# A change to a kernel

A Trainium2 kernel in raw Bass. Each change is traced through the code before it is run; then its result is given, and at the end why.

## The inputs

From the reference program:

~~~python
D_MODEL = 1024
BATCH = 1
SEQ = 512
DEPTH = 2
DEC_BATCH = 8
DEC_SEQ = 4
PAST_LEN = 256
PAGE_SIZE = 128
M_HEADS = 4
M_WIDTH = D_MODEL // 2
M_HEAD_DIM = M_WIDTH // M_HEADS
M_CONV = 4
M_CHUNK = 64
HEAD_DIM = 64
N_WIDTH = D_MODEL // 2
N_HEADS = N_WIDTH // HEAD_DIM
N_KV = 2
KV_W = N_KV * HEAD_DIM
CMP_STRIDE = 16
CMP_LEN = 2 * CMP_STRIDE
CMP_HID = 128
SEL_BLOCK = 64
SEL_TOP = 16
WINDOW = 512
Q_BLOCK = 128
ROT_DIM = HEAD_DIM // 4
ROPE_THETA = 500000.0
D_FF = -(-8 * D_MODEL // (3 * 256)) * 256
EPS = 1e-6
NEG = -1e30
TINY = 1e-30
FORCE_SCORE = 1e9
SPLIT_SIZES = (M_WIDTH, M_WIDTH, M_WIDTH, M_HEADS, M_HEADS, N_WIDTH, 6 * KV_W, 3 * N_HEADS, D_MODEL, D_MODEL)
IN_WIDTH = sum(SPLIT_SIZES)
kernel_name = 'hybrid_mlstm_nsa_decoder_step'
~~~

The reference program's inputs, by name, type and shape:

~~~text
x_prompt: float32 [1, 512, 1024]
x_sample: float32 [8, 4, 1024]
cache_kv_pages: float32 [2, 20, 128, 4, 2, 64]
page_table: int32 [8, 2]
cache_win: float32 [2, 8, 256, 2, 2, 64]
state_mlstm_C: float32 [2, 8, 4, 128, 128]
state_mlstm_n: float32 [2, 8, 4, 128]
state_mlstm_m: float32 [2, 8, 4]
state_mlstm_conv: float32 [2, 8, 3, 512]
norm1_g: float32 [2, 1024]
w_in: float32 [2, 1024, 4896]
b_gates: float32 [2, 8]
conv_w: float32 [2, 4, 512]
conv_b: float32 [2, 512]
w_mq: float32 [2, 4, 128, 128]
w_mk: float32 [2, 4, 128, 128]
mlstm_norm_g: float32 [2, 512]
cmp_pe_k: float32 [2, 32, 64]
cmp_pe_v: float32 [2, 32, 64]
cmp_w1_k: float32 [2, 32, 64, 128]
cmp_w2_k: float32 [2, 128, 64]
cmp_w1_v: float32 [2, 32, 64, 128]
cmp_w2_v: float32 [2, 128, 64]
w_branch_a: float32 [2, 512, 1024]
w_branch_b: float32 [2, 512, 1024]
w_out: float32 [2, 1024, 1024]
norm2_g: float32 [2, 1024]
w_ffn_up: float32 [2, 1024, 5632]
w_ffn_down: float32 [2, 2816, 1024]
final_norm_g: float32 [1024]
~~~

## The kernel

This version passes the check below. Parts that the changes do not touch are left out, as marked.

~~~python
import itertools
from contextlib import ExitStack
import numpy as np
import concourse.bass as bass
from concourse import mybir
ALU = mybir.AluOpType
ACT = mybir.ActivationFunctionType
F32 = mybir.dt.float32
I32 = mybir.dt.int32
F32R = mybir.dt.float32r
AX = mybir.AxisListType
P = 128
DEPTH, D, SEQ, DECB, DECT, PAST, PAGE = 2, 1024, 512, 8, 4, 256, 128
KC = D // P
NS = DECB * DECT
N = SEQ + NS
NHALF = N // 2
MH, MD = 4, 128
NH, NKV, HD = 8, 2, 64
R = NH // NKV
CONV = 4
STRIDE, CLEN, HID = 16, 32, 128
NFF = 2816 // P
# ... lines 24 to 32 left out
UW = (CONV - 1) + SEQ + DECB * (CONV - 1 + DECT)
NFH = NFF // 2
K_ORDER = (2, 3, 0, 1)
QK_TAIL = [("k", 2), ("rope", 0), ("k", 3), ("rope", 4), ("rope", 1), ("rope", 5), ("k", 0), ("mn", 0), ("rope", 2), ("rope", 3), ("k", 1)]
ROPE_ORDER = [n for kind, n in QK_TAIL if kind == "rope"]
UNITS = ([("u", m) for m in range(4)] + [("kv", n) for n in range(3)] + [("v", n) for n in range(4)]
         + [("o", m) for m in range(4)] + [("q", m) for m in range(4)] + [("k", m) for m in K_ORDER]
         + [("w1", n) for n in range(8)]
         + [("ga", m) for m in range(KC)] + [(w, m) for m in range(KC) for w in ("gb", "ab")]
         + [("out", m) for m in range(KC)]
         + [u for f in range(2) for u in
            [(w, m) for m in range(f * NFH, (f + 1) * NFH) for w in ("fg", "fu")] + [("dn", n) for n in range(f * NFH, (f + 1) * NFH)]])
# ... lines 45 to 51 stand in the diff
          + [("out", m) for m in range(KC)]
          + [g for f in range(2) for g in
             [(w, m) for m in range(f * NFH, (f + 1) * NFH) for w in ("fg", "fu")] + [("dn", f * KC + m) for m in range(KC)]])
GROUPS.insert(GROUPS.index(("fg", 0)) + 1, ("n2", 0))
GROUP = {key: n for n, key in enumerate(GROUPS)}
SPLITS = [key for key in UNITS if key[0] in ("kv", "v", "o", "q", "k", "ga", "gb", "ab", "out", "fg", "fu", "dn")]
SPLIT = {key: n for n, key in enumerate(SPLITS)}
NK = MH * (TT + 1)
HALVES = [(key, a) for key in [(w, m) for w in ("o", "q") for m in range(4)] for a in range(2)]
FILLS = HALVES[:TT] + [("pc", 0)] + HALVES[TT:]
FILL_STEPS = [k for k in range(NK) if k % (TT + 1) < TT or k == TT]
FILL_AT = {k: e for e, k in enumerate(FILL_STEPS)}
FILL = {what: e for e, what in enumerate(FILLS)}
SRING = 3
VSPLIT, OSPLIT = 3, 7
QSPLIT, GSPLIT = OSPLIT + 4, OSPLIT + 12
LSPLIT = GSPLIT + KC
FRESH = [n for at, slots in ((0, 3), (VSPLIT, 2), (OSPLIT, 2), (LSPLIT, SRING)) for n in range(at, at + slots)]
# ... lines 70 to 84 left out
SMALL, SMALL_W = columns([("n1g", KC), ("n2g", KC), ("mng", MH), ("cw", 4 * CONV), ("cb", 4), ("wmq", MH * MD),
# ... lines 86 to 91 left out
MIX, MIX_W = columns([("upad", 4 * UW), ("cT", 4 * N), ("ctmp", 2 * N), ("qm", MH * N), ("km", MH * N),
# ... lines 93 to 96 left out
assert CORE_W <= 4 * UW + 4 * N + 2 * N
# ... lines 98 to 109 left out
MIX_AT = HA_AT + MH * N + R * N
LATE, LATE_W = columns([("before", MIX_AT), ("w", 2 * SRING * UCOLS), ("mh", KC * N), ("ml", KC * N),
                        ("sg", 2 * N), ("mt", 2 * N), ("t", 2 * N)])
AH_AT = LATE["mh"][0]
AL_FIRST = (MIX_AT - HA_AT) // N - 2
AL_REST_AT = AH_AT + NFH * N
# ... lines 116 to 122 stand in the diff
             "mix_stored": 32, "raw_stored": 32, "nsa_stored": 48, "num_copied": 4, "den_read": 4, "num_ready": 4,
             "pn_ready": 1, "sq_ready": 16, "sq_used": 14, "h_ready": 8, "conv_ready": 4, "c_ready": 4, "ln_ready": 1,
             "rows_ready": 1, "wexp_ready": 1, "bc_done": 8, "bc_ready": 8, "ms_done": 20, "gm_ready": 20, "e_ready": 20,
             "st_ready": 20, "nd_done": 20, "head_fin": 4, "qi_ready": 4, "msq_ready": 4, "ha_ready": 4, "vb_ready": 4,
             "cs_done": 4, "c_decayed": 4, "kw_summed": 3, "pc_done": 1, "rope_ready": 6, "hid_ready": 2,
             "cmp_done": 1, "cmp_ready": 1, "qb_ready": 1, "s_done": 38, "max_ready": 38, "exp_done": 38, "weight_ready": 30,
# ... lines 129 to 131 left out
def build_step(nc, xT_in, W_in, small_in, const_in, c0_in, pages_in, table_in, win_in, cwin_in,
               y_out, fm_out, raw_out, knew_out, tm_out, u_out, pC_out, pn_out, m_out, sC_out, oldwin_out, x_kept):
    with ExitStack() as ctx:
        def sb(name, shape, dt=F32):
            return ctx.enter_context(nc.sbuf_tensor(name, shape, dt))
        def sem(name):
            return ctx.enter_context(nc.semaphore(name))
        def since(layer, s, n):
            return layer * PER_LAYER[s.name] + n
        def group(layer, key):
            return layer * len(GROUPS) + GROUP[key]
        def unit_of(layer, key):
            return layer * len(UNITS) + UNIT[key]
# ... lines 145 to 150 left out
        xT = sb("xT", [P, KC, N])
# ... lines 152 to 175 left out
        ring = sb("ring", [P, RING, UCOLS])
# ... lines 177 to 182 left out
        rstd = sb("rstd", [P, N])
# ... lines 184 to 215 left out
        def sml(name, pattern=None, **k):
            return cut(SMALL, name, pattern, small, **k)
        hT = big[:, MIX["qm"][0]:MIX["km"][1]].rearrange("p (k n) -> p k n", k=KC)
        ifg = cut(MIX, "vb")[:, 0:(TT + 1) * 64].rearrange("p (i n) -> p i n", i=TT + 1)
        upad = cut(MIX, "upad", "p (c n) -> p c n", c=4)
# ... lines 221 to 259 left out
        def row(n):
            if n < 4:
                return hbrows[0:MH, n, :]
            return (rstd[0:MH, :], sq[0:MH, 0, :], acc[0:MH, :], sq[0:MH, 1, :])[n - 4]
# ... lines 264 to 267 left out
        squares = (sq[:, 0, :], sq[:, 1, :], rstd[:, :], acc[:, :])
# ... lines 269 to 273 left out
        def pair(q, cols=NHALF, rows=P):
            s = q % 4
            return ps[0:rows, 2 * s:2 * s + 2, 0:cols]
        def bc(ap, shape):
            return ap.to_broadcast(shape)
# ... lines 279 to 282 left out
        cneg = con("cneg", "p (i n) -> p i n", i=TT)
        c01 = con("c01", "p (i n) -> p i n", i=TT)
        nneg = con("nneg", "p (a n) -> p a n", a=2)
        kneg = con("kneg", "p (a n) -> p a n", a=2)
        tsel = con("tsel", "p (a n) -> p a n", a=2)
        unit_landed = [sem(f"unit_landed{s}") for s in range(RING)]
# ... lines 289 to 294 stand in the diff
        small_landed = sem("small_landed")
        scales_landed = sem("scales_landed")
        page_landed = [sem(f"page_landed{i}") for i in range(4)]
        raw_ready = sem("raw_ready")
        page_arranged = sem("page_arranged")
        sel_landed = sem("sel_landed")
# ... lines 301 to 304 left out
        history_ready = sem("history_ready")
# ... lines 306 to 321 left out
        u_stored = sem("u_stored")
# ... lines 323 to 331 left out
        h_ready = sem("h_ready")
# ... lines 333 to 353 left out
        fill_done = sem("fill_done")
        fill_free = sem("fill_free")
        scale_ready = sem("scale_ready")
        scale_done = sem("scale_done")
        o_gated = sem("o_gated")
        q_moved = sem("q_moved")
# ... lines 360 to 384 left out
        x_landed = [ctx.enter_context(nc.semaphore(f"x_landed{k}")) for k in range(KC)]
# ... lines 386 to 466 left out
        def read_out(layer, eng, key):
            q = group(layer, key)
            eng.wait_ge(pair_free[q % 4], q // 4 + 1)
        def unit_used(layer, n, eng):
            kind, m = UNITS[n]
# ... lines 472 to 475 left out
            else:
                eng.wait_ge(pair_done, group(layer, (kind, m)) + 1)
        def split_used(layer, eng, n):
            kind, m = SPLITS[n]
# ... lines 480 to 483 left out
            elif kind in ("o", "q"):
                eng.wait_ge(fill_done, since(layer, fill_done, FILL[SPLITS[n], 1] + 1))
            elif kind != "dn":
                eng.wait_ge(pair_done, group(layer, ("b", m) if kind == "ab" else SPLITS[n]) + 1)
            else:
# ... lines 489 to 491 left out
                else:
                    eng.wait_ge(pair_done, group(layer, ("dn", f * KC + KC - 1)) + 1)
# ... lines 494 to 503 left out
        def late_events():
# ... lines 505 to 509 left out
            for f in range(2):
# ... lines 511 to 516 left out
                for c in range(KC * NFH):
                    if c % 8 == 0:
                        yield "unit", ("dn", f * NFH + c // 8)
                    if c % NFH == NFH - 1:
                        yield "group", ("dn", f * KC + c // NFH)
        def halves_ended(k):
            return [e for e, c in GATE_AT.get(k, []) if c == GATE_PARTS - 1]
        def sync_layer(sp, layer):
            def scales(n):
                sp.dma_start(small[:, 0:SMALL_FIRST], small_in[n][:, 0:SMALL_FIRST]).then_inc(scales_landed, 16)
            def small_rest(n):
                sp.dma_start(small[:, SMALL_FIRST:SMALL_W], small_in[n][:, SMALL_FIRST:SMALL_W]).then_inc(small_landed, 16)
            def unit(n):
                at = layer * len(UNITS) + n
# ... lines 531 to 539 stand in the diff
                    sp.dma_start(const[:, :], const_in).then_inc(const_landed, 16)
                    sp.dma_start(table[:, :], table_in).then_inc(table_landed, 16)
                unit(n)
                if layer + 1 < DEPTH and UNITS[n] == ("fg", NFH):
                    sp.wait_ge(t_ready, since(layer, t_ready, KC))
                    scales(layer + 1)
                    small_rest(layer + 1)
        def gpsimd_layer(pool, layer):
            pool.wait_ge(pair_done, group(layer, ("n1", 0)) + 1)
# ... lines 549 to 554 left out
            pool.wait_ge(small_landed, since(layer, small_landed, 16))
            pool.memset(upad[:, :, 0:CONV - 1], 0.0)
            us = upad[:, :, CONV - 1 + SEQ:UW].rearrange("p c (b t) -> p c b t", b=DECB)
            cs = sml("cs", "p (c b t) -> p c b t", c=4, b=DECB)
            for c in range(4):
                last = pool.tensor_copy(us[:, c, :, 0:CONV - 1], cs[:, c])
            last.then_inc(history_ready, 1)
            pool.wait_ge(history_ready, since(layer, history_ready, 1))
            if layer:
                pool.dma_start(x_kept, xT[:, :, :]).then_inc(x_spilled, 16)
            for m in range(4):
                read_out(layer, pool, ("u", m))
            pool.dma_start(u_out[layer], upad[:, :, SEQ:UW]).then_inc(u_stored, 16)
            pool.wait_ge(rows_ready, since(layer, rows_ready, 1))
            pool.dma_start(m_out[layer], row(M_)).then_inc(mix_stored, 16)
            def values_by_seq(h):
# ... lines 571 to 573 left out
                pool.tensor_tensor(vb[0:NS], bc(v.unsqueeze(1), [NS, DECB, MD]), bc(con("blk")[0:NS, :].unsqueeze(2), [NS, DECB, MD]),
                                   ALU.mult).then_inc(vb_ready, 1)
# ... lines 576 to 587 left out
            for h in range(MH):
                if h == 2:
                    pool.wait_ge(fill_free, since(layer, fill_free, FILL["pc", 0] + 1))
# ... lines 591 to 596 left out
                pool.tensor_tensor(C, C, bc(dec, [P, DECB, MD]), ALU.mult).then_inc(c_decayed, 1)
# ... lines 598 to 622 left out
            last.then_inc(raw_ready, 1)
            for n in range(4, DECB * NPG):
                pool.wait_ge(page_arranged, since(layer, page_arranged, n - 3))
                load_page(n)
            pool.wait_ge(fill_free, since(layer, fill_free, len(FILLS)))
            pool.wait_ge(num_ready, since(layer, num_ready, MH))
            pool.tensor_copy(qT, qtmp).then_inc(q_moved, 1)
            pool.wait_ge(pair_done, group(layer, ("gb", 0)))
# ... lines 631 to 639 left out
            for n in range(DECB * NPG):
                b, j = divmod(n, NPG)
                pool.dma_start(selp[:, b, j, :, :],
                               page_of(n)[:, 2 * PAGE:4 * PAGE].rearrange("p (v s) -> p v s", v=2)).then_inc(sel_landed, 16)
# ... lines 644 to 652 left out
            pool.wait_ge(sel_landed, since(layer, sel_landed, 16 * DECB * NPG))
            if layer:
                pool.wait_ge(x_spilled, 16 * layer)
            for m in range(KC):
                pool.wait_ge(ga_ready, since(layer, ga_ready, m + 1))
                pool.dma_start(xT[:, m, :], x_kept[:, m, :] if layer else xT_in[:, m, :]).then_inc(x_back[m], 16)
        def tensor_layer(pe, layer):
            def landed(key):
                n = unit_of(layer, key)
                pe.wait_ge(unit_landed[n % RING], 16 * (n // RING + 1))
                return ring[:, n % RING, :]
            def begin(key):
                q = group(layer, key)
                if q >= 4:
                    pe.wait_ge(pair_free[q % 4], q // 4)
                return pair(q)
# ... lines 669 to 684 stand in the diff
                    pe.wait_ge(sq_used, since(layer, sq_used, base + KC - 1))
                for a in range(2):
                    mm = pe.matmul(out[:, a, :], ones[:, :], acc[:, a * NHALF:(a + 1) * NHALF], start=True, stop=True)
                mm.then_inc(pair_done, 1)
            def product3(key, unit_key, hi, lo, ready=None):
                n = SPLIT[unit_key]
                pe.wait_ge(wl_ready, since(layer, wl_ready, n + 1))
                out = begin(key)
                for k in range(KC):
                    if ready is not None:
                        pe.wait_ge(ready[0], since(layer, ready[0], ready[1] + k + 1))
                    mm = passes(out, n, k, hi[:, k, :], lo[:, k, :], k == 0, k == KC - 1)
                return mm
            def branch_product(kind, m, hi, lo, first, ready):
                n = SPLIT[("ab", m)]
                pe.wait_ge(wl_ready, since(layer, wl_ready, n + 1))
                out = begin((kind, m))
                for k in range(4):
                    pe.wait_ge(ready, since(layer, ready, k + 1))
                    mm = passes(out, n, first + k, hi[k], lo[:, k, :], k == 0, k == 3)
                return mm
            def passes(out, n, k, hi, lo, first, last):
                wh, wl, _ = split_weights(n)
                for w, x, start, stop in ((wh, hi, first, False), (wh, lo, False, False), (wl, hi, False, last)):
                    for a in range(2):
                        mm = pe.matmul(out[:, a, :], w[:, k * P:(k + 1) * P], x[:, a * NHALF:(a + 1) * NHALF],
                                       start=start, stop=stop)
                return mm
            def all_stored(n):
                pe.wait_ge(stored, since(n, stored, 32))
                pe.wait_ge(u_stored, since(n, u_stored, 16))
                pe.wait_ge(mix_stored, since(n, mix_stored, 32))
# ... lines 717 to 732 stand in the diff
                pe.wait_ge(wl_ready, since(layer, wl_ready, unit + 1))
                wh, wl, _ = split_weights(unit)
                for i in range(TT + 1):
                    if n == 0 and i % 2 == 0:
                        begin((name, i // 2))
# ... lines 738 to 745 left out
                    if n == wide - 1 and (i % 2 or i == TT):
                        mm.then_inc(pair_done, 1)
                return mm
            pe.wait_ge(xl_ready, since(layer, xl_ready, KC))
            for n in range(3):
                sweep("kv", n, KV_STEP, KVC)
# ... lines 752 to 754 left out
            s = 2 * (group(layer, ("kv", 2)) % 4)
# ... lines 756 to 761 left out
            def fm3(kind, m):
                product3((kind, m), (kind, m), xh, xl).then_inc(pair_done, 1)
            pe.wait_ge(small_landed, since(layer, small_landed, 16))
            for h in range(MH):
                for name in ("mq", "mk"):
# ... lines 767 to 771 left out
                    mm.then_inc(pair_done, 1)
# ... lines 773 to 783 left out
            mm.then_inc(pair_done, 1)
            for i in range(TT):
# ... lines 786 to 790 left out
                mm.then_inc(pair_done, 1)
# ... lines 792 to 835 left out
            def new_state(h):
# ... lines 837 to 841 left out
                if h == MH - 1:
                    pe.wait_ge(fill_free, since(layer, fill_free, len(FILLS)))
                mm = pe.matmul(new_n(h), k, con("blk")[0:NS, :], start=True, stop=True)
                mm.then_inc(cs_done, 1)
            def fill(k):
                e = FILL_AT[k]
                key, a = FILLS[e]
                if e >= 1:
                    pe.wait_ge(fill_free, since(layer, fill_free, e))
                if key == "pc":
# ... lines 852 to 855 left out
                    mm.then_inc(fill_done, 1)
# ... lines 857 to 866 left out
                mm.then_inc(fill_done, 1)
# ... lines 868 to 894 left out
            for x, (kind, n) in enumerate(QK_TAIL):
# ... lines 896 to 900 left out
                elif x == 2:
                    pe.wait_ge(head_fin, since(layer, head_fin, MH))
                    pe.wait_ge(fill_free, since(layer, fill_free, len(FILLS)))
# ... lines 904 to 908 left out
                if kind == "mn":
# ... lines 910 to 914 left out
                    mm.then_inc(pair_done, 1)
                    continue
                src = qtmp[:, n, :] if n < 4 else kT[:, n - 4, :]
                if n < 4:
                    pe.wait_ge(fill_free, since(layer, fill_free, FILL[("q", n), 1] + 1))
# ... lines 920 to 923 left out
                mm.then_inc(pair_done, 1)
# ... lines 925 to 974 left out
            def samp_scores(k):
                _, hb, _, _, (br,), region = STEPS[k]
                pe.wait_ge(exp_done, since(layer, exp_done, before(k) + 1))
                if br == 1:
                    pe.wait_ge(qb_ready, since(layer, qb_ready, 1))
                    pe.wait_ge(sel_landed, since(layer, sel_landed, 16 * DECB * NPG))
# ... lines 981 to 1020 left out
            def turn_output(hb):
                pe.wait_ge(so_copied, since(layer, so_copied, hb + 1))
                pe.transpose(ps[:, 7, P:2 * P], so[:, hb, :], ident).then_inc(so_turned, 1)
# ... lines 1024 to 1036 left out
            pe.wait_ge(raw_ready, since(layer, raw_ready, 1))
            pe.wait_ge(page_arranged, since(layer, page_arranged, DECB * NPG))
# ... lines 1039 to 1042 left out
            def head_scales(h):
# ... lines 1044 to 1048 left out
                mm.then_inc(scale_done, 1)
            pe.wait_ge(scale_ready, since(layer, scale_ready, 1))
# ... lines 1051 to 1057 left out
            pe.wait_ge(q_moved, since(layer, q_moved, 1))
# ... lines 1059 to 1101 left out
            for m in range(KC):
                product3(("gb", m), ("gb", m), xh, xl).then_inc(pair_done, 1)
                branch_product("a", m, ha_high, ha_low, 0, ha_low_ready).then_inc(pair_done, 1)
                branch_product("b", m, hb_high, hb_low, MH, hb_low_ready).then_inc(pair_done, 1)
            for m in range(KC):
                product3(("out", m), ("out", m), mh, ml, (merged_ready, 0)).then_inc(pair_done, 1)
            for f in range(2):
                for m in range(f * NFH, (f + 1) * NFH):
                    for w in ("fg", "fu"):
                        product3((w, m), (w, m), xh, xl, (xl_ready, KC)).then_inc(pair_done, 1)
                        if (w, m) == ("fg", 0):
                            norm_sum(("n2", 0), 0)
                for m in range(KC):
# ... lines 1115 to 1123 left out
                    mm.then_inc(pair_done, 1)
# ... lines 1125 to 1127 left out
        def scalar_layer(act, layer):
# ... lines 1129 to 1133 left out
            def done(key):
                q = group(layer, key)
                act.wait_ge(pair_done, q + 1)
                return pair(q), pair_free[q % 4]
            def square(k, base):
                if k == 0:
                    act.activation(acc[:, :], xT[:, 0, :], ACT.Square).then_inc(sq_ready, 1)
# ... lines 1141 to 1143 left out
                act.activation(sq[:, k % 2, :], xT[:, k, :], ACT.Square).then_inc(sq_ready, 1)
            def split_high(n):
                if n >= len(SPLITS):
                    return
                hi, _, slots = split_weights(n)
                if n not in FRESH:
                    split_used(layer, act, n - slots)
                u = unit_of(layer, SPLITS[n])
                act.wait_ge(unit_landed[u % RING], 16 * (u // RING + 1))
                act.copy(hi, ring[:, u % RING, 0:hi.shape[1]]).then_inc(wh_ready, 1)
            def root(key):
                out, free = done(key)
                act.activation(halves(rstd[:, :]), out, ACT.Sqrt, bias=eps[:, :], scale=1.0 / D).then_inc(free, 1)
            root(("n1", 0))
            for k in range(KC):
                act.wait_ge(h_ready, since(layer, h_ready, k + 1))
                act.copy(xh[:, k, :], hT[:, k, :]).then_inc(xh_ready, 1)
# ... lines 1161 to 1178 stand in the diff
            act.wait_ge(history_ready, since(layer, history_ready, 1))
            for i in range(TT + 1):
                free = done(("kv", i // 2))[1]
                src, rows = token_rows("kv", layer, i)
                act.copy(ifg[0:rows, i, :].rearrange("p (a n) -> p a n", a=2)[:, :, 0:MH],
                         src[:, 2 * P + 24:KVC].rearrange("p (a n) -> p a n", a=2)).then_inc(if_copied, 1)
                act.copy(vkv[0:rows, i, :], src[:, 0:2 * P])
                ins = act.activation(gate[0:rows, i, :], src[:, 2 * P:2 * P + 24], ACT.Sigmoid)
                if i % 2:
                    ins.then_inc(free, 1)
            split_high(VSPLIT + 2)
            q = group(layer, ("kv", 2))
            s = 2 * (q % 4)
            act.wait_ge(if_turned, since(layer, if_turned, 1))
            act.wait_ge(small_landed, since(layer, small_landed, 16))
            for cols, out in ((slice(0, SEQ), ps[:, s + 1, 0:SEQ]), (slice(SEQ, N), ps[:, s, KVC:KVC + NS])):
                act.activation(row(I_)[:, cols], out[0:MH], ACT.Identity, bias=sml("bi")[0:MH, :])
                ins = act.copy(row(A_)[:, cols], out[32:32 + MH])
            ins.then_inc(pair_free[q % 4], 1)
            read_out(layer, act, ("kv", 2))
            link(act.activation(row(Z_), row(A_), ACT.Identity, bias=sml("bf")[0:MH, :]))
# ... lines 1200 to 1202 left out
            for n in (VSPLIT + 3, OSPLIT, OSPLIT + 1):
                split_high(n)
            for i in range(TT + 1):
                free = done(("v", i // 2))[1]
                src, rows = token_rows("v", layer, i)
                ins = act.copy(vtm[0:rows, i, :], src)
                if i % 2 or i == TT:
                    ins.then_inc(free, 1)
# ... lines 1211 to 1215 left out
            for h in range(MH):
                for name, dst, scale in (("mq", qm, 1.0), ("mk", km, MD ** -0.5)):
                    out, free = done((name, h))
                    act.activation(halves(dst[:, h, :]), out, ACT.Copy, scale=scale).then_inc(free, 1)
            act.wait_ge(pair_done, group(layer, ("k", 2)))
            act.wait_ge(u_stored, since(layer, u_stored, 16))
            read_out(layer, act, ("aw", 0))
            def spread(h):
# ... lines 1224 to 1228 left out
                act.copy(halves(gbc[:, h % 2, :]), ps[:, 6:8, 0:NHALF]).then_inc(bc_ready, 1)
                act.wait_ge(bc_done, since(layer, bc_done, 2 * h + 2))
                act.copy(inter[:, h % 2, :], ps[:, 6, NHALF:NHALF + NS])
                act.copy(halves(enm[:, h % 3, :]), ps[:, 6:8, 0:NHALF]).then_inc(bc_ready, 1)
            def copy_num(h):
                act.wait_ge(nd_done, since(layer, nd_done, (h + 1) * (TT + 1)))
                act.copy(qm[:, h, 0:SEQ], ps[:, 2, :]).then_inc(num_copied, 1)
            def fill_out(k):
# ... lines 1237 to 1240 left out
                act.wait_ge(fill_done, since(layer, fill_done, e + 1))
                cols = slice(a * NHALF, (a + 1) * NHALF)
                if key == "pc":
                    act.copy(pCs, ps[:, 5, :].rearrange("p (h e) -> p h e", h=MH)).then_inc(fill_free, 1)
                elif key[0] == "o":
                    act.copy(haT[:, key[1], cols], ps[:, 5, 0:NHALF]).then_inc(fill_free, 1)
                else:
                    act.wait_ge(kw_summed, since(layer, kw_summed, TT - 1))
                    act.activation(qtmp[:, key[1], cols], ps[:, 5, 0:NHALF], ACT.Copy, scale=HD ** -0.5).then_inc(fill_free, 1)
# ... lines 1250 to 1279 left out
            ins.then_inc(o_gated, 1)
            act.wait_ge(mix_stored, since(layer, mix_stored, 32))
            for kind, m in QK_TAIL:
                if kind == "mn":
                    out, free = done(("mn", 0))
                    act.activation(halves(scales), out[0:MH], ACT.Sqrt, bias=eps[0:MH, :], scale=1.0 / MD).then_inc(free, 1)
                if kind != "k":
                    continue
                out, free = done(("k", m))
                if m < 2:
                    act.wait_ge(raw_ready, since(layer, raw_ready, 1))
                    chunks = raw[:, m, :, :].rearrange("p l n -> p n l")
                    act.copy(chunks[:, 0:NHALF // STRIDE, :], out[:, 0, :].rearrange("p (n l) -> p n l", l=STRIDE))
                    act.copy(chunks[:, NHALF // STRIDE:PBLK, :], out[:, 1, 0:SEQ - NHALF].rearrange("p (n l) -> p n l", l=STRIDE))
                    act.copy(knew[:, m, :], out[:, 1, SEQ - NHALF:NHALF]).then_inc(free, 1)
                else:
                    act.copy(halves(kT[:, m - 2, :]), out).then_inc(free, 1)
# ... lines 1297 to 1315 left out
            def outputs(k):
                i, g, _, _, _, _ = STEPS[k]
                act.wait_ge(o_done, since(layer, o_done, pieces_through(k)))
                if i is not None:
                    act.copy(hbT[:, :, i * P:(i + 1) * P], ps[:, 7, :].rearrange("p (r t) -> p r t", r=R)).then_inc(hb_ready, 1)
                else:
                    hb = STEPS[k][1]
                    act.copy(so[:, hb, :], ps[:, 7, 0:P]).then_inc(so_copied, 1)
                    act.wait_ge(so_turned, since(layer, so_turned, hb + 1))
# ... lines 1325 to 1341 left out
            act.copy(vcs, ps[:, 5, P:2 * P]).then_inc(cmp_ready, 1)
# ... lines 1343 to 1345 left out
            for h in range(MH):
                act.copy(ha_high[h], haT[:, h, :]).then_inc(ha_high_ready, 1)
            split_high(GSPLIT)
            split_high(GSPLIT + 1)
            def gate_out(e):
                m, a = divmod(e, 2)
                act.wait_ge(gate_done, since(layer, gate_done, e + 1))
                act.copy(xT[:, m, a * NHALF:(a + 1) * NHALF], ps[:, 0, 0:NHALF]).then_inc(gate_free, 1)
# ... lines 1354 to 1356 left out
            for k in range(NSTEP):
# ... lines 1358 to 1363 left out
                for x, blocks in chunks_of(k):
                    if evac_on_act(x):
# ... lines 1366 to 1369 left out
                        if STEPS[k][0] is not None or blocks[0][0] == 0:
                            act.copy(PT[0:rows, x % 2, 0:cols], ps[0:rows, 5 + x % 2, 0:cols]).then_inc(t_free[x % 2], 1)
                        else:
                            act.copy(PT[:, x % 2, 0:2 * P], ps[:, 5 + x % 2, 0:2 * P])
                            act.copy(PT[0:NS, x % 2, 2 * P:3 * P], ps[0:NS, 5 + x % 2, 2 * P:3 * P]).then_inc(t_free[x % 2], 1)
# ... lines 1375 to 1380 left out
                if k in (LAST_PROMPT + 1, LAST_PROMPT + 2):
                    act.wait_ge(s_done, since(layer, s_done, LAST_PROMPT + 1))
                    act.wait_ge(qb_ready, since(layer, qb_ready, 1))
                    split_high(LSPLIT + k - LAST_PROMPT - 1)
            outputs(NSTEP - 1)
            act.wait_ge(nsa_stored, since(layer, nsa_stored, 48))
            split_high(LSPLIT + 2)
            act.wait_ge(hb_ready, since(layer, hb_ready, len(ENDS)))
            for r in range(R):
                act.copy(hb_high[r], hbT[:, r, :]).then_inc(hb_high_ready, 1)
            for what, key in late_events():
                name, m = key
                if what == "unit":
                    split_high(SPLIT[key] + SRING)
                elif what == "kept":
                    if m >= 1:
                        read_out(layer, act, ("a", m - 1))
                    act.activation(sg[:, 0, :], xT[:, m, :], ACT.Sigmoid).then_inc(ga_ready, 1)
                elif name == "gb":
                    out, free = done(key)
                    if m >= 1:
                        read_out(layer, act, ("b", m - 1))
                    act.activation(halves(sg[:, 1, :]), out, ACT.Sigmoid).then_inc(free, 1)
                elif name == "out":
                    read_out(layer, act, key)
                    act.wait_ge(t_ready, since(layer, t_ready, m + 1))
                    act.copy(xh[:, m, :], tbuf[:, m % 2, :]).then_inc(th_ready, 1)
                    square(m, 0)
                elif name == "n2":
                    root(key)
                elif name == "dn" and m >= KC:
                    read_out(layer, act, key)
                    square(m - KC, KC - 1)
# ... lines 1414 to 1419 stand in the diff
                steps[0] += 1
                ins.then_inc(dve_step, 1)
                dve.wait_ge(dve_step, steps[0])
            def done(key):
                q = group(layer, key)
                dve.wait_ge(pair_done, q + 1)
                return pair(q), pair_free[q % 4]
# ... lines 1427 to 1431 left out
            def split_low(n):
                if n >= len(SPLITS):
                    return
                u = unit_of(layer, SPLITS[n])
                dve.wait_ge(wh_ready, since(layer, wh_ready, n + 1))
                hi, lo, _ = split_weights(n)
                dve.tensor_tensor(lo, ring[:, u % RING, 0:hi.shape[1]], hi.bitcast(F32),
                                  ALU.subtract).then_inc(wl_ready, 1)
# ... lines 1440 to 1458 stand in the diff
                us = upad[:, m, 3 + SEQ:UW].rearrange("p (b t) -> p b t", b=DECB)
                up, dp = upad[:, m, 0:3 + SEQ], ctmp[:, m % 2, 0:SEQ]
                dsm = ctmp[:, m % 2, SEQ:N].rearrange("p (b t) -> p b t", b=DECB)
                dve.tensor_scalar(dp, up[:, 0:SEQ], cw[:, m, 0:1], sml("cb")[:, m:m + 1], ALU.mult, ALU.add)
                link(dve.tensor_scalar(dsm, us[:, :, 0:DECT], cw[:, m, 0:1], sml("cb")[:, m:m + 1], ALU.mult, ALU.add))
                for j in range(1, CONV):
                    dve.scalar_tensor_tensor(out=dp, in0=up[:, j:j + SEQ], scalar=cw[:, m, j:j + 1], in1=dp, op0=ALU.mult, op1=ALU.add)
                    ins = dve.scalar_tensor_tensor(out=dsm, in0=us[:, :, j:j + DECT], scalar=cw[:, m, j:j + 1], in1=dsm,
                                                   op0=ALU.mult, op1=ALU.add)
# ... lines 1468 to 1471 left out
            for n in range(VSPLIT + 1, OSPLIT + 2):
                split_low(n)
            dve.wait_ge(small_landed, since(layer, small_landed, 16))
# ... lines 1475 to 1478 left out
            m0 = sml("m0")[0:MH, :]
# ... lines 1480 to 1482 left out
            dve.tensor_tensor_scan(out=row(F_)[:, 0:SEQ], data0=row(A_)[:, 0:SEQ], data1=lf[:, 0:SEQ], initial=0.0,
                                   op0=ALU.mult, op1=ALU.add)
# ... lines 1485 to 1539 left out
            def quotient(h):
                dve.wait_ge(num_copied, since(layer, num_copied, h + 1))
                dve.tensor_tensor(qm[:, h, :], qm[:, h, :], enm[:, h % 3, :], ALU.mult).then_inc(num_ready, 1)
            masked(0)
            masked(1)
            for k in range(MH * (TT + 1)):
                h, j = divmod(k, TT + 1)
                if j == 0:
# ... lines 1548 to 1552 left out
                    dve.tensor_tensor(per_seq(qi[:, 1, :]), per_seq(qi[:, 0, :]), bc(n0.unsqueeze(2), [P, DECB, DECT]),
                                      ALU.mult).then_inc(qi_ready, 1)
# ... lines 1555 to 1558 left out
                if j < TT:
                    w = SEQ - j * P
                    dve.tensor_tensor(St[:, k % 2, 0:w], ps[:, k % 2, 0:w], Et[:, k % 2, 0:w], ALU.mult).then_inc(st_ready, 1)
                else:
                    dve.tensor_tensor(St[0:NS, k % 2, 0:NS], ps[0:NS, k % 2, 0:NS], Et[0:NS, k % 2, 0:NS], ALU.mult).then_inc(st_ready, 1)
# ... lines 1564 to 1594 left out
            def arrange(n):
# ... lines 1596 to 1600 left out
                ins.then_inc(page_arranged, 1)
            def rope(n):
                out, free = done(("rope", n))
                turned = ROPE_ORDER.index(n)
                src = qtmp[:, n, :] if n < 4 else kT[:, n - 4, :]
# ... lines 1606 to 1608 left out
                dve.tensor_tensor(halves(rtmp[:, 0, :]), out, halves(sin), ALU.mult).then_inc(free, 1)
# ... lines 1610 to 1617 left out
            dve.wait_ge(raw_ready, since(layer, raw_ready, 1))
# ... lines 1619 to 1629 left out
            dve.reciprocal(scales, scales).then_inc(scale_ready, 1)
            rope(3)
            dve.wait_ge(o_gated, since(layer, o_gated, 1))
            for h in range(MH):
                dve.wait_ge(scale_done, since(layer, scale_done, h + 1))
# ... lines 1635 to 1637 left out
                dve.tensor_tensor(haT[:, h, :], haT[:, h, :], qm[:, h, :], ALU.mult).then_inc(ha_ready, 1)
            dve.wait_ge(q_moved, since(layer, q_moved, 1))
# ... lines 1640 to 1665 left out
            def weight_and_max(k, m):
# ... lines 1667 to 1678 left out
                if k is not None:
# ... lines 1680 to 1689 left out
                    else:
                        link(ins)
                        dve.tensor_tensor(prob(k), prob(k), bc(stat[:, 8 + k % 3, 0:n].unsqueeze(2), [P, n, NCP]),
                                          ALU.mult).then_inc(cp_ready, 1)
# ... lines 1694 to 1735 left out
            for what, key in late_events():
# ... lines 1737 to 1739 left out
                elif name in ("a", "b"):
# ... lines 1741 to 1745 left out
                    else:
                        read_out(layer, dve, ("gb", m))
                    out, free = done(key)
                    dve.tensor_tensor(halves(mt[:, n, :]), out, halves(sg[:, n, :]), ALU.mult).then_inc(free, 1)
                    if n == 1:
                        read_out(layer, dve, ("a", m))
                        read_out(layer, dve, ("b", m))
                        link(dve.tensor_tensor(tbuf[:, 0, :], mt[:, 0, :], mt[:, 1, :], ALU.add))
                        split(tbuf[:, 0, :], mh[:, m, :], ml[:, m, :], merged_ready)
                elif name in ("out", "dn"):
                    out, free = done(key)
# ... lines 1757 to 1759 left out
                    dve.tensor_tensor(halves(xT[:, c, :]), halves(xT[:, c, :]), out, ALU.add).then_inc(free, 1)
                    if name == "out":
                        read_out(layer, dve, key)
                        if m >= 2:
                            dve.wait_ge(th_ready, since(layer, th_ready, m - 1))
                        dve.tensor_scalar(tbuf[:, m % 2, :], xT[:, m, :], sml("n2g")[:, m:m + 1], None, ALU.mult).then_inc(t_ready, 1)
# ... lines 1766 to 1769 left out
                        if m >= 1:
                            low_half(m - 1)
                        if m == KC - 1:
                            low_half(m)
                        if m >= 1:
# ... lines 1775 to 1780 stand in the diff
                elif name == "fg":
                    out, free = done(key)
                    if m >= 2:
                        dve.wait_ge(act_ready, since(layer, act_ready, m - 1))
                    dve.tensor_tensor(halves(sg[:, m % 2, :]), out, halves(rstd[:, :]), ALU.mult).then_inc(free, 1)
                    read_out(layer, dve, key)
                    dve.sem_inc(up_scaled, 1)
                elif name == "fu":
                    out, free = done(key)
                    if m >= 1:
                        dve.wait_ge(act_ready, since(layer, act_ready, m))
                    dve.tensor_tensor(halves(tbuf[:, 1, :]), out, halves(rstd[:, :]), ALU.mult).then_inc(free, 1)
                    read_out(layer, dve, key)
                    dve.wait_ge(silu_ready, since(layer, silu_ready, m + 1))
                    link(dve.tensor_tensor(tbuf[:, 0, :], tbuf[:, 1, :], sg[:, m % 2, :], ALU.mult))
                    if m % NFH == 0:
                        dve.wait_ge(pair_done, group(layer, key) + 1)
                    split(tbuf[:, 0, :], ah[:, m % NFH, :], al(m % NFH), act_ready)
        yT = slab[:, MIX_AT:MIX_AT + KC * N].rearrange("p (k n) -> p k n", k=KC)
# ... lines 1800 to 1807 stand in the diff
                    sp.wait_ge(fin_y, k + 1)
                    sp.dma_start(y_out[:, k, :], yT[:, k, :]).then_inc(fin_stored, 16)
                sp.wait_ge(fin_stored, 16 * KC)
            @block.gpsimd
            def _(pool):
                for layer in range(DEPTH):
                    gpsimd_layer(pool, layer)
            @block.tensor
            def _(pe):
                for layer in range(DEPTH):
                    tensor_layer(pe, layer)
                pe.wait_ge(sq_used, since(DEPTH, sq_used, 0))
                for s in range(4):
                    pe.wait_ge(pair_free[s], DEPTH * len(GROUPS) // 4)
                for a in range(2):
                    mm = pe.matmul(ps[:, a, 0:NHALF], ones[:, :], acc[:, a * NHALF:(a + 1) * NHALF], start=True, stop=True)
                mm.then_inc(fin_done, 1)
            @block.scalar
            def _(act):
                for k in range(KC):
                    act.wait_ge(x_landed[k], 16)
                    if k >= 3:
                        act.wait_ge(start_added, k - 2)
                    act.activation(acc[:, :] if k == 0 else sq[:, k % 2, :], xT[:, k, :], ACT.Square).then_inc(start_squared, 1)
                for layer in range(DEPTH):
                    scalar_layer(act, layer)
                act.wait_ge(fin_done, 1)
                act.activation(halves(rstd[:, :]), ps[:, 0:2, 0:NHALF], ACT.Sqrt, bias=eps[:, :], scale=1.0 / D).then_inc(fin_root, 1)
            @block.vector
            def _(dve):
# ... lines 1838 to 1847 stand in the diff
                dve.reciprocal(rstd[:, :], rstd[:, :]).then_inc(fin_step, 1)
                dve.wait_ge(fin_step, 1)
                fng = con("fng")
                for k in range(KC):
                    dve.scalar_tensor_tensor(out=yT[:, k, :], in0=xT[:, k, :], scalar=fng[:, k:k + 1], in1=rstd[:, :],
                                             op0=ALU.mult, op1=ALU.mult).then_inc(fin_y, 1)
# ... lines 1854 to 1898 left out
def weight_units(l, w):
    w_in = w["w_in"][l]
    at = np.cumsum([0, 512, 512, 512, 4, 4, 512, 768, 24, D, D])
    u, v, o, ig, fg, q, kv, ng, ga, gb = (w_in[:, a:b] for a, b in zip(at[:-1], at[1:]))
    kv = kv.reshape(D, 6, P)
# ... lines 1904 to 1930 left out
    dn = w["w_ffn_down"][l].reshape(2, NFH, P, KC, P).transpose(0, 3, 1, 2, 4).reshape(2, NFH, 8, P, P)
# ... lines 1932 to 1962 left out
def kernel(**inputs):
# ... lines 1964 to 2007 left out
    fm, tmv = o["fm"], o["tm"]
# ... lines 2009 to 2033 left out
~~~

## The check

Each version is built for the chip and then run in the instruction-level simulator with its race detector on. The run must end, and the outputs must be finite and agree with the reference within bounds. A version can fail by a data race, a semaphore race, a deadlock, NaN or inf, wrong values, a read of memory that it has not written, or a refusal by the build. The simulator fills memory that was never written with NaN and refuses most reads of bytes that still belong to an earlier tile.

## Change 1, to the kernel above

~~~diff
--- before.py
+++ after.py
@@ -45,7 +45,7 @@
 UNIT = {key: n for n, key in enumerate(UNITS)}
 RING = 4
 UCOLS = 1024
-GROUPS = ([("n1", 0)] + [("u", m) for m in range(4)] + [(w, n) for w in ("kv", "v") for n in range(3)]
+GROUPS = ([("u", 0), ("n1", 0)] + [("u", m) for m in range(1, 4)] + [(w, n) for w in ("kv", "v") for n in range(3)]
           + [(w, h) for h in range(MH) for w in ("mq", "mk")]
           + [("aw", 0)] + [("kw", i) for i in range(TT)] + QK_TAIL
           + [(w, m) for m in range(KC) for w in ("gb", "a", "b")]
@@ -116,7 +116,7 @@
 assert NSA["kT"][0] >= 4 * UCOLS and HA_AT + AL_FIRST * N <= MIX_AT
 assert AL_REST_AT + (NFH - AL_FIRST) * N <= LATE["ml"][1]
 SLAB_W = max(MIX_AT + max(MIX_W, NSA_W), LATE_W + N)
-PER_LAYER = {"so_copied": 2, "so_turned": 2, "fill_done": len(FILLS), "fill_free": len(FILLS), "scale_ready": 1, "scale_done": MH, "o_gated": 1, "q_moved": 1, "up_scaled": NFF, "silu_ready": NFF, "scales_landed": 16, "small_landed": 16, "raw_ready": 1, "page_arranged": 16, "sel_landed": 256,
+PER_LAYER = {"so_copied": 2, "so_turned": 2, "fill_done": len(FILLS), "fill_free": len(FILLS), "scale_ready": 1, "u_scaled": 4, "scale_done": MH, "o_gated": 1, "q_moved": 1, "up_scaled": NFF, "silu_ready": NFF, "scales_landed": 16, "small_landed": 16, "raw_ready": 1, "page_arranged": 16, "sel_landed": 256,
              "win_landed": 16, "stored": 32, "cstored": 64, "history_ready": 1, "v_used": 3, "if_copied": 5, "if_turned": 1, "w1_used": 8, "dn_used": 20,
              "wh_ready": 117, "wl_ready": 117, "xh_ready": 8, "xl_ready": 16, "t_ready": 8, "th_ready": 8,
              "ha_high_ready": 4, "ha_low_ready": 4, "hb_high_ready": 4, "hb_low_ready": 4, "act_ready": 22, "u_stored": 16,
@@ -289,6 +289,7 @@
         pair_done = sem("pair_done")
         pair_free = [sem(f"pair_free{s}") for s in range(4)]
         up_scaled = sem("up_scaled")
+        u_scaled = sem("u_scaled")
         silu_ready = sem("silu_ready")
         so_copied = sem("so_copied")
         so_turned = sem("so_turned")
@@ -531,9 +532,15 @@
                 if at >= RING:
                     unit_used(*divmod(at - RING, len(UNITS)), sp)
                 sp.dma_start(ring[:, at % RING, :], W_in[layer, n]).then_inc(unit_landed[at % RING], 16)
+            def load_x(chunks):
+                for k in chunks:
+                    sp.dma_start(xT[:, k, :], xT_in[:, k, :]).then_inc(x_landed[k], 16)
             if layer == 0:
                 scales(0)
+                load_x(range(2))
             for n in range(len(UNITS)):
+                if layer == 0 and n == 1:
+                    load_x(range(2, KC))
                 if layer == 0 and n == 2:
                     small_rest(0)
                 if layer == 0 and n == RING:
@@ -669,16 +676,6 @@
             def drained(q):
                 for s in range(4):
                     pe.wait_ge(pair_free[s], (q - s + 3) // 4)
-            def product(key, unit_key, src, kcs, ready=None):
-                w = landed(unit_key).rearrange("p (k m) -> p k m", m=P)
-                out = begin(key)
-                for k in range(kcs):
-                    if ready is not None:
-                        pe.wait_ge(ready[0], since(layer, ready[0], ready[1] + k + 1))
-                    for a in range(2):
-                        mm = pe.matmul(out[:, a, :], w[:, k, :], src[:, k, a * NHALF:(a + 1) * NHALF],
-                                       start=(k == 0), stop=(k == kcs - 1))
-                return mm
             def norm_sum(key, base):
                 out = begin(key)
                 if base is not None:
@@ -717,16 +714,29 @@
                 pe.wait_ge(cstored, since(n, cstored, 16 * MH))
                 pe.wait_ge(raw_stored, since(n, raw_stored, 32))
                 pe.wait_ge(nsa_stored, since(n, nsa_stored, 48))
+            if layer:
+                all_stored(layer - 1)
+            def raw_product(m):
+                pe.wait_ge(u_scaled, since(layer, u_scaled, m + 1))
+                w = landed(("u", m)).rearrange("p (k m) -> p k m", m=P)
+                out = begin(("u", m))
+                for k in range(KC):
+                    if m == 0 and layer == 0:
+                        pe.wait_ge(x_landed[k], 16)
+                    elif m == 0:
+                        read_out(layer - 1, pe, ("dn", KC + k))
+                    for a in range(2):
+                        mm = pe.matmul(out[:, a, :], w[:, k, :], xT[:, k, a * NHALF:(a + 1) * NHALF],
+                                       start=(k == 0), stop=(k == KC - 1))
+                mm.then_inc(pair_done, 1)
+            raw_product(0)
             if layer == 0:
                 pe.wait_ge(start_added, KC - 1)
             else:
-                all_stored(layer - 1)
                 pe.wait_ge(sq_used, since(layer, sq_used, 0))
             norm_sum(("n1", 0), None)
-            def fm(kind, m, src=hT, kcs=KC, ready=None):
-                product((kind, m), (kind, m), src, kcs, ready=ready).then_inc(pair_done, 1)
-            for m in range(4):
-                fm("u", m, ready=(h_ready, 0))
+            for m in range(1, 4):
+                raw_product(m)
             def sweep(name, n, step, width):
                 wide = KC // step + (KC % step > 0)
                 unit = SPLIT[(name, n)]
@@ -1161,18 +1171,12 @@
             def conv_out(m):
                 act.wait_ge(conv_ready, since(layer, conv_ready, m + 1))
                 act.activation(cT[:, m, :], ctmp[:, m % 2, :], ACT.Silu).then_inc(c_ready, 1)
-            for m in range(4):
-                if m < 3:
-                    split_high(m)
-                out, free = done(("u", m))
-                act.copy(upad[:, m, 3:3 + NHALF], out[:, 0, :])
-                act.copy(upad[:, m, 3 + NHALF:3 + SEQ], out[:, 1, 0:SEQ - NHALF])
-                us = upad[:, m, 3 + SEQ:UW].rearrange("p (b t) -> p b t", b=DECB)
-                act.copy(us[:, :, 3:7], out[:, 1, SEQ - NHALF:NHALF].rearrange("p (b t) -> p b t", b=DECB)).then_inc(free, 1)
-                if m in (1, 2):
-                    conv_out(m - 1)
+            for m in range(3):
+                split_high(m)
             act.wait_ge(xl_ready, since(layer, xl_ready, KC))
             split_high(VSPLIT)
+            conv_out(0)
+            conv_out(1)
             split_high(VSPLIT + 1)
             conv_out(2)
             conv_out(3)
@@ -1414,6 +1418,11 @@
                 elif name == "fg":
                     act.wait_ge(up_scaled, since(layer, up_scaled, m + 1))
                     act.activation(sg[:, m % 2, :], sg[:, m % 2, :], ACT.Silu).then_inc(silu_ready, 1)
+        def scale_u(dve, layer, m):
+            u = unit_of(layer, ("u", m))
+            dve.wait_ge(unit_landed[u % RING], 16 * (u // RING + 1))
+            w = ring[:, u % RING, :].rearrange("p (k m) -> p k m", m=P)
+            dve.tensor_tensor(w, w, bc(sml("n1g").unsqueeze(2), [P, KC, P]), ALU.mult).then_inc(u_scaled, 1)
         def vector_layer(dve, layer):
             steps = dve_steps
             def link(ins):
@@ -1440,19 +1449,33 @@
             def split(t, hi, lo, ready):
                 link(dve.tensor_copy(hi, t))
                 dve.tensor_tensor(lo, t, hi.bitcast(F32), ALU.subtract).then_inc(ready, 1)
-            dve.wait_ge(scales_landed, since(layer, scales_landed, 16))
             read_out(layer, dve, ("n1", 0))
             link(dve.reciprocal(rstd[:, :], rstd[:, :]))
+            def take_u(m):
+                out, free = done(("u", m))
+                us = upad[:, m, 3 + SEQ:UW].rearrange("p (b t) -> p b t", b=DECB)
+                dve.tensor_tensor(upad[:, m, 3:3 + NHALF], out[:, 0, :], rstd[:, 0:NHALF], ALU.mult)
+                dve.tensor_tensor(upad[:, m, 3 + NHALF:3 + SEQ], out[:, 1, 0:SEQ - NHALF], rstd[:, NHALF:SEQ], ALU.mult)
+                dve.tensor_tensor(us[:, :, 3:7], out[:, 1, SEQ - NHALF:NHALF].rearrange("p (b t) -> p b t", b=DECB),
+                                  rstd[:, SEQ:N].rearrange("p (b t) -> p b t", b=DECB), ALU.mult).then_inc(free, 1)
+            dve.wait_ge(u_stored, since(layer, u_stored, 0))
+            dve.wait_ge(history_ready, since(layer, history_ready, 1))
+            take_u(0)
             for k in range(KC):
                 dve.scalar_tensor_tensor(out=hT[:, k, :], in0=xT[:, k, :], scalar=sml("n1g")[:, k:k + 1], in1=rstd[:, :],
                                          op0=ALU.mult, op1=ALU.mult).then_inc(h_ready, 1)
+            take_u(1)
             for k in range(KC):
                 dve.wait_ge(xh_ready, since(layer, xh_ready, k + 1))
                 dve.tensor_tensor(xl[:, k, :], hT[:, k, :], xh[:, k, :].bitcast(F32), ALU.subtract).then_inc(xl_ready, 1)
-            dve.wait_ge(history_ready, since(layer, history_ready, 1))
             cw = sml("cw", "p (c j) -> p c j", c=4)
+            take_u(2)
+            for m in range(3):
+                split_low(m)
+            take_u(3)
             for m in range(4):
-                split_low(m)
+                if m == 1:
+                    split_low(VSPLIT)
                 read_out(layer, dve, ("u", m))
                 if m >= 2:
                     dve.wait_ge(c_ready, since(layer, c_ready, m - 1))
@@ -1775,6 +1798,10 @@
                             add_square(m, 0)
                     if name == "dn" and m > KC:
                         add_square(m - KC, 1)
+                    if name == "dn" and KC + 3 <= m < KC + 7 and layer + 1 < DEPTH:
+                        if m == KC + 3:
+                            dve.wait_ge(scales_landed, since(layer + 1, scales_landed, 16))
+                        scale_u(dve, layer + 1, m - KC - 3)
                 elif name == "n2":
                     read_out(layer, dve, key)
                     link(dve.reciprocal(rstd[:, :], rstd[:, :]))
@@ -1800,8 +1827,6 @@
         with nc.Block() as block:
             @block.sync
             def _(sp):
-                for k in range(KC):
-                    sp.dma_start(xT[:, k, :], xT_in[:, k, :]).then_inc(x_landed[k], 16)
                 for layer in range(DEPTH):
                     sync_layer(sp, layer)
                 for k in range(KC):
@@ -1838,10 +1863,15 @@
                 dve.memset(ones[:, :], 1.0)
                 dve.memset(eps[:, :], EPS)
                 for k in range(1, KC):
+                    if k == 2:
+                        dve.wait_ge(scales_landed, 16)
+                        scale_u(dve, 0, 0)
                     dve.wait_ge(start_squared, k + 1)
                     if k >= 2:
                         dve.wait_ge(start_added, k - 1)
                     dve.tensor_tensor(acc[:, :], acc[:, :], sq[:, k % 2, :], ALU.add).then_inc(start_added, 1)
+                for m in range(1, 4):
+                    scale_u(dve, 0, m)
                 for layer in range(DEPTH):
                     vector_layer(dve, layer)
                 dve.wait_ge(fin_root, 1)
~~~

### Trace

1. The diff in order.
- GROUPS: `("u", 0)` before `("n1", 0)`; PSUM pairs 0 and 1 swap users.
- PER_LAYER and semaphore list: new `u_scaled`, 4 per layer.
- sync: xT loads move into `sync_layer(0)`, chunks 0-1 before unit 0 and chunks 2-7 before unit 1.
- tensor: `product`/`fm` replaced by `raw_product`, which reads xT; `all_stored` moves up.
- scalar: `("u", m)` evacuation removed; `split_high` and `conv_out` reordered.
- vector: `scale_u` multiplies ring slots by n1g; `take_u` writes upad times rstd; a wait on `u_stored` is new and the one on `history_ready` is placed earlier; `split_low` reordered.
- vector late loop: `scale_u` of the next layer at dn KC+3..KC+6.
- vector prologue: `scale_u(0, 0)` at k = 2, the other three after the loop.

2. Group numbers. The count is 1+4+6+8+1+4+11+24+8+60+1 = 128, still a multiple of 4. Now u0=0, n1=1, u1=2, u2=3, u3=4, kv0=5; all from u1 onward are unchanged. PE issues u0, n1, u1, u2, u3, so `pair_done` rises in GROUPS order. Vector frees pair 0 (u0), scalar frees pair 1 (n1), vector frees pairs 2, 3 and 0 again (u3). `begin(u3)` waits `pair_free[0] >= 1`, which is `take_u(0)`. In layer 1, u0 has q=128 and waits `pair_free[0] >= 32`, given by dn KC+4 (q=124); n1 has q=129 and waits for q=125 on pair 1. `pair_done` and `pair_free` order the engines that share a bank.

3. Does the layer 0 start close a cycle? Sync issues scales, x0, x1, u0, x2-x7, u1, small_rest, u2, u3 without a slot wait. Vector at k=2 waits `scales_landed` 16 and `unit_landed[0]` 16, scales slot 0, then goes on adding squares. Scalar at k=3 needs `start_added >= 1`, given at k=1 before the scaling. PE waits `u_scaled >= 1`, `x_landed[k]`, then `start_added >= 7`. Nothing points back.

4. Does anybody see a half-scaled ring slot? `scale_u` writes after `unit_landed` reaches 16*(u//4+1), and PE waits `u_scaled`. The next load into the slot goes through `unit_used`, whose printed branch waits `pair_done >= group(u, m) + 1`, after the product. For layer 1, `since(1, u_scaled, m+1)` is 5..8. The multiply has equal shapes [128, 8, 128], both SBUF inputs starting at partition 0: legal.

5. Does scaling at dn KC+3 block the vector engine for ever? UNITS has 63+66 = 129 entries, so u0 of layer 1 is unit 129 and needs unit 125, dn 18, local j=7, to be used. In `late_events`, group KC+3 falls at c=43, after unit events j=0..5. Scalar at event j runs `split_high(SPLIT[key] + SRING)`, so j=5 splits j=8. The vector's own offset and the split branch of `unit_used` are left out. With offset 2, vector has split j=7 at j=5 (exactly enough); c=54: j=8 against need 8; c=65: 10 against 9; c=76: 10 (the last) against 10. Offset 3 also suffices; only offset 1 would hang. Scalar's wait at event j is for PE's use of unit j; for j=4, which splits j=7, that is c=39, before any group that the stuck vector engine has yet to free. No printed line makes a cycle.

6. Is n1g of layer 1 there? Sync issues `scales(layer + 1)` after unit ("fg", 11) and `t_ready` KC; vector waits `scales_landed` 32 at KC+3. n2g is read before `t_ready` rises, so the overwrite is ordered. The wait removed from the head of `vector_layer` is covered by this one and by the prologue's.

7. Is xT final when PE reads it in layer 1? The add on `xT[:, c, :]` carries `then_inc(free, 1)`, and PE runs `read_out(layer - 1, pe, ("dn", KC + k))` for each k in product 0. Products 1-3 follow in PE order. `x_spilled` only reads xT; the write-backs come far later, behind later groups.

8. upad. Layer 1's upad overlays the late split weights. `take_u(0)` follows `done(u0)` and `read_out(n1)`, both behind all layer 0 matmuls, which complete in order; `u_stored` of layer 0 is waited too. The history columns come from pool, waited by `history_ready`. Pool waits `pair_done >= 2` and `small_landed`, then writes them; the n1 matmul needs nothing from `take_u`. Pool lines 549-554 are left out; were they to wait on `h_ready`, there would be a cycle, but nothing printed shows it.

9. rstd now lives longer: `take_u(3)` reads it after xl is done. `row(4)` is `rstd[0:MH, :]`. Can a row write overwrite it first? The kv groups need only `split_low(0..2)` and pairs 1, 2, 3, so kv can finish before `take_u(3)`. Scalar, however, runs `conv_out(0)`..`conv_out(3)` before the row writes; `conv_ready` rises on vector only after `take_u(3)`, and the m=3 convolution is behind `read_out(layer, dve, ("u", 3))`. Closed. The reciprocal is linked before `take_u(0)`.

10. Order of scalar against vector. Scalar splits 0,1,2, waits `xl_ready` 8, then splits 3. Unit 7 needs u3 done, hence `take_u(0)`: already past. Vector does `split_low` 0,1,2, `take_u(3)`, conv 0, `split_low(3)` (needs `wh_ready` 4, before `conv_out(0)`), conv 1, then waits `c_ready >= 1`: scalar's `conv_out(0)` needs only `conv_ready` 1. `split_high(4)` uses unit 8, behind kv0's unit 4, already split. `wl_ready` still rises in index order. `split_high(VSPLIT)` now precedes `conv_out(0)`; hT is no longer read by PE, and its vector and scalar readers end before `xl_ready` 8.

11. The convolution reads upad after `read_out` on the third `take_u` write; the first two precede it on the in-order vector queue. Columns: 272 + 240 + 32 = 544, with 8x4 views on both sides. Each `take_u` op has one PSUM input and fp32 SBUF output, legal. Pool's u_out DMA waits all four `read_out`s.

12. Values. (W * g) @ x * rstd equals W @ (g * x * rstd): rstd depends on the token column only and g on the contraction row only, partition p of chunk k, matching n1g[:, k]. Only fp32 rounding differs.

13. `product` and `fm` are gone; the printed kv, q, o, k, gate and ffn paths use `sweep`, `fills`, `fm3`, `product3` or `passes`. `all_stored` stands at nearly the same PE position and depends on earlier stores.

14. Nothing printed fails. The riskiest new wait is `scale_u` at KC+3 for unit 129, whose count works at a vector split offset of 2 or more; the riskiest access is the late rstd read, closed by `conv_ready` before the row writes. The remaining doubt is a hang through the left-out lines. The forecast is a pass.

Verdict before the run: it passes the check (chance of passing: 84 in 100).

### Result

The version passed the check. It also gave the right result on a Trainium2 chip.

## Why change 1 passed

A near version deadlocked:

~~~text
DeadlockException: Deadlock detected!
simulate(): machine quiescent with 9 timeline(s) still parked — deadlock:
  Core 0: DVE waits for SP, SP waits for DVE.
  Core 0: DVE is stuck at I-22191 (TensorTensor, kernel.py:1425): unit_landed1 (Sem101) is 512 and must be >= 528. SP I-342 (DMACopy, kernel.py:534) would add 16, but comes 2 instructions after I-338, where SP is stuck; 32 more instructions would add to it.
  Core 0: SP is stuck at I-338 (DMACopy, kernel.py:534): wl_ready (Sem135) is 111 and must be >= 112. DVE I-22193 (TensorTensor, kernel.py:1447) would add 1, but comes 1 instruction after I-22191, where DVE is stuck; 122 more instructions would add to it.
[cut]
~~~

From that version to this one:

~~~diff
--- before.py
+++ after.py
@@ -1799,8 +1799,8 @@
                     if name == "dn" and m > KC:
                         add_square(m - KC, 1)
-                    if name == "dn" and KC <= m < KC + 4 and layer + 1 < DEPTH:
-                        if m == KC:
+                    if name == "dn" and KC + 3 <= m < KC + 7 and layer + 1 < DEPTH:
+                        if m == KC + 3:
                             dve.wait_ge(scales_landed, since(layer + 1, scales_landed, 16))
-                        scale_u(dve, layer + 1, m - KC)
+                        scale_u(dve, layer + 1, m - KC - 3)
                 elif name == "n2":
                     read_out(layer, dve, key)
~~~

The riskiest place is `scale_u` for the next layer inside the late loop: the vector engine waits for a load that itself needs vector splits. UNITS has 129 entries, so layer 1's `("u", 0)` is unit 129, ring slot 1, count 16*(129//4+1) = 528. Sync issues it only after the loads of units 127 and 128, and needs dn units j=5, 6 and 7 (units 123 to 125) split.

The near version called `scale_u` at group `KC`, c=10, after unit events j=0 and 1 only. Its message shows exactly this: `unit_landed1` is 512 and must be >= 528, while sync needs `wl_ready` >= 112, the split with index 111, which is dn j=5, and the vector engine stands at 111. So event j=1 had split up to j=4, a lead of three, and the split sync needed came after the stuck wait.

The line `KC + 3 <= m < KC + 7` keeps it right. The four groups fall at c=43, 54, 65 and 76. With a lead of three, j=8, 9 and 10 (the last) are split by the first three, against needs of j=7, 8, 9 and 10. The rule comes from code and message: an in-order engine may not wait for a load that needs its own later work.

The trace in hindsight. The forecast was right. Step 5 decided it: it named the cycle, the ring slot's need (dn j=7 for unit 129) and the c values 43, 54, 65 and 76. It rested on the left-out vector offset and the left-out split branch of `unit_used`. The near version's message settles both: the vector engine runs three ahead, and a dn slot is released by `wl_ready`.

One statement in step 5 is false: "only offset 1 would hang". Offset 0 would hang too, with j=5 split against a need of 7. Step 8 left open the unseen pool lines; the pass shows that they make no cycle.

To carry over. When an in-order engine gets a wait for a prefetched ring load of the next layer, count which earlier slot that load and the loads queued before it need released, and check that this engine has already issued every release.
